# A change to a kernel

A Trainium2 kernel in Tile. Each change is traced through the code before it is run; then its result is given, and at the end why.

## The inputs

From the reference program:

~~~python
D_MODEL = 2048
BATCH = 1
SEQ = 256
DEPTH = 1
GLA_HEADS = 4
GLA_KEY_DIM = D_MODEL // 2
GLA_VAL_DIM = D_MODEL
GLA_HEAD_K = GLA_KEY_DIM // GLA_HEADS
GLA_HEAD_V = GLA_VAL_DIM // GLA_HEADS
GK_RANK = 16
GATE_LOGIT_NORMALIZER = 16.0
GLA_CHUNK = 64
DIFF_HEAD_DIM = 64
DIFF_HEADS = D_MODEL // (2 * DIFF_HEAD_DIM)
DIFF_QK_DIM = DIFF_HEADS * 2 * DIFF_HEAD_DIM
DIFF_VAL_DIM = DIFF_HEADS * 2 * DIFF_HEAD_DIM
Q_BLOCK = 128
SPLIT_SIZES = (
    GLA_KEY_DIM,
    GLA_KEY_DIM,
    GLA_VAL_DIM,
    GLA_VAL_DIM,
    GK_RANK,
    DIFF_QK_DIM,
    DIFF_QK_DIM,
    DIFF_VAL_DIM,
    DIFF_VAL_DIM,
    D_MODEL,
    D_MODEL,
)
N_IN = 4 * GLA_KEY_DIM // 2 + 2 * GLA_VAL_DIM + GK_RANK + 2 * DIFF_QK_DIM + 2 * DIFF_VAL_DIM + 2 * D_MODEL
EPS = 1e-6
kernel_name = "gla_diffattn_gated_hybrid"
_drawn_inputs = setup_inputs
def setup_inputs(seed: int = 0) -> dict:
    key = jax.random.key(seed)
    ks = jax.random.split(key, 13)
    f32 = jnp.float32
    x = jax.random.normal(ks[0], (BATCH, SEQ, D_MODEL), f32)
    pre_norm_g = 1.0 + 0.02 * jax.random.normal(ks[1], (DEPTH, D_MODEL), f32)
    post_norm_g = 1.0 + 0.02 * jax.random.normal(ks[2], (DEPTH, D_MODEL), f32)
    w_in = jax.random.normal(ks[3], (DEPTH, D_MODEL, N_IN), f32) * D_MODEL ** -0.5
    gla_gk_w2 = jax.random.normal(ks[4], (DEPTH, GK_RANK, GLA_KEY_DIM), f32) * GK_RANK ** -0.5
    gla_gk_b = 0.1 * jax.random.normal(ks[5], (DEPTH, GLA_KEY_DIM), f32)
    gla_norm_g = 1.0 + 0.02 * jax.random.normal(ks[6], (DEPTH, GLA_HEAD_V), f32)
    diff_lambda = 0.1 * jax.random.normal(ks[7], (DEPTH, 4, DIFF_HEAD_DIM), f32)
    diff_norm_g = 1.0 + 0.02 * jax.random.normal(ks[8], (DEPTH, 2 * DIFF_HEAD_DIM), f32)
    w_branch_a = jax.random.normal(ks[9], (DEPTH, GLA_VAL_DIM, D_MODEL), f32) * GLA_VAL_DIM ** -0.5
    w_branch_b = jax.random.normal(ks[10], (DEPTH, DIFF_VAL_DIM, D_MODEL), f32) * DIFF_VAL_DIM ** -0.5
    w_out = jax.random.normal(ks[11], (DEPTH, D_MODEL, D_MODEL), f32) * D_MODEL ** -0.5
    return {"x": x, "pre_norm_g": pre_norm_g, "post_norm_g": post_norm_g, "w_in": w_in,
            "gla_gk_w2": gla_gk_w2, "gla_gk_b": gla_gk_b, "gla_norm_g": gla_norm_g,
            "diff_lambda": diff_lambda, "diff_norm_g": diff_norm_g,
            "w_branch_a": w_branch_a, "w_branch_b": w_branch_b, "w_out": w_out}
def setup_inputs(seed=0):
    import zlib
    import numpy as np
    out = dict(_drawn_inputs(seed))
    spreads = {}
    factors = {}
    for name, (base, spread) in spreads.items():
        noise = np.random.default_rng([zlib.crc32(name.encode()), seed]).standard_normal(out[name].shape)
        drawn = base * np.exp(spread * noise) if base else spread * noise
        out[name] = __import__('jax').numpy.asarray(drawn.astype(out[name].dtype))
    for name, factor in factors.items():
        out[name] = (out[name] * factor).astype(out[name].dtype)
    return out
~~~

## The kernel

This version passes the check below.

~~~python
from contextlib import ExitStack
import concourse.bass as bass
from concourse import mybir
from concourse._compat import with_exitstack
F32 = mybir.dt.float32
F32R = mybir.dt.float32r
BF16 = mybir.dt.bfloat16
U8 = mybir.dt.uint8
AF = mybir.ActivationFunctionType
ALU = mybir.AluOpType
AX = mybir.AxisListType
P = 128
D = 2048
S = 256
KT = D // P
EPS = 1e-6
LAM_INIT = 0.2
LEVELS = (1, 2, 4, 8, 16, 32, 64)
VG = (416, 416, 416, 416, 400)
RANK = 16
AHEAD = 4
WARM = 8
def chunk_plan():
    plan = []
    at = 0
    for g, n in enumerate(VG):
        lr = RANK if g == 0 else 0
        plan.append((f"v{g}", "tok", "w_in", ([(6144, RANK)] if lr else []) + [(2048 + at, n - lr if lr else n)]))
        at += n - lr
    for hf in range(2):
        for name, base in (("k", 1024), ("q", 0)):
            for c in range(4):
                plan.append((f"{name}{hf}{c}", "chan", "w_in", [(base + 512 * hf + P * c, P)]))
    for g in range(4):
        plan.append((f"ag{g}", "tok", "w_in", [(4096 + 512 * g, 512)]))
    o = 6144 + RANK
    def heads(g):
        plan.append((f"dv{g}", "tok", "w_in", [(o + 4096 + 512 * g, 512)]))
        plan.append((f"bg{g}", "tok", "w_in", [(o + 6144 + 512 * g, 512)]))
        for pair in range(2):
            for n, name in enumerate(("dq", "dk")):
                for c in (2 * pair, 2 * pair + 1):
                    plan.append((f"{name}{g}{c}", "chan", "w_in", [(o + 2048 * n + 512 * g + P * c, P)]))
    def gate(br, f):
        plan.append((f"m{br}{f}", "chan", "w_in", [(o + 8192 + 2048 * br + P * f, P)]))
    def branch(br, f):
        plan.append((f"y{br}{f}", "chan", ("w_branch_a", "w_branch_b")[br], [(P * f, P)]))
    heads(0)
    heads(1)
    for f in range(KT):
        gate(0, f)
        branch(0, f)
    heads(2)
    heads(3)
    for f in range(KT):
        gate(1, f)
    for f in range(KT):
        branch(1, f)
    for g in range(4):
        plan.append((f"o{g}", "tok", "w_out", [(512 * g, 512)]))
    return plan
@with_exitstack
def hybrid_kernel(ctx: ExitStack, tc, xt, xn, preg, postg, w, w2, gkb, glag, lamv, diffg, ident_d, causal_d, lmask_d, out):
    nc = tc.nc
    pe, act, dve, pool, sp = nc.tensor, nc.scalar, nc.vector, nc.gpsimd, nc.sync
    const = ctx.enter_context(tc.tile_pool(name="const", bufs=1))
    wpool = ctx.enter_context(tc.tile_pool(name="wpool", bufs=3))
    big = ctx.enter_context(tc.tile_pool(name="big", bufs=32))
    small = ctx.enter_context(tc.tile_pool(name="small", bufs=2))
    psum = ctx.enter_context(tc.tile_pool(name="psum", bufs=4, space=bass.MemoryType.PSUM))
    count = [0]
    def u(shape, name, dtype=F32):
        count[0] += 1
        return big.tile(shape, dtype, tag="u", name=f"{name}_{count[0]}")
    def sm(shape, name, dtype=F32, bufs=2):
        count[0] += 1
        return small.tile(shape, dtype, tag=name, name=f"{name}_{count[0]}", bufs=bufs)
    def t2(shape, name):
        count[0] += 1
        return small.tile(shape, F32, tag="t2", name=f"{name}_{count[0]}", bufs=8)
    def ps(tag):
        count[0] += 1
        return psum.tile([P, 512], F32, tag=tag, name=f"{tag}_{count[0]}")
    def f32(ap):
        return ap.bitcast(F32)
    plan = chunk_plan()
    halves = []
    off = 0
    for key, kind, _, cols in plan:
        n = sum(c for _, c in cols)
        size = (4 if kind == "tok" else KT) * n
        for _ in range(KT // 4 if kind == "tok" else 1):
            halves += [(key, off, size, 0), (key, off, size, 1)]
            off += size * P
    ready = {}
    emitted = [0]
    raws = {}
    def emit_half():
        j = emitted[0]
        emitted[0] += 1
        key, at, size, h = halves[j]
        if h == 0:
            raws[at] = wpool.tile([P, 2048], F32, tag="raw", name=f"raw_{at}")
        raw = raws[at]
        src = w[at : at + P * size].rearrange("(p n) -> p n", p=P)
        n = size // 2
        fine = 2 if j == 0 else 1
        if h == 0:
            if j < 8:
                load_x(j)
            for a, b in ((0, n // 2), (n // 2, n), (n, size)) if j == 0 else ((0, n), (n, size)) if j < 8 else ((0, size),):
                sp.dma_start(raw[:, a:b], src[:, a:b])
            if j < 8:
                load_x(j + 1)
        if j < 8:
            prep_x(2 * j)
            if j:
                prep_x(2 * j + 1)
                square_x(j)
        if key == "o3" and j + 1 < len(halves):
            hi_t, lo_t = u([P, 1024], "keep", F32R), u([P, 1024], "keep", F32R)
        else:
            hi_t = wpool.tile([P, 1024], F32R, tag="hi", name=f"hi_{j}")
            lo_t = wpool.tile([P, 1024], F32R, tag="lo", name=f"lo_{j}")
        for i in range(fine):
            a, b = n * i // fine, n * (i + 1) // fine
            r = raw[:, n * h + a : n * h + b]
            act.activation(hi_t[:, a:b], r, AF.Copy)
            dve.tensor_tensor(out=lo_t[:, a:b], in0=r, in1=f32(hi_t[:, a:b]), op=ALU.subtract)
            if j == 0 and i == 0:
                prep_x(1)
                square_x(0)
        ready[j] = (key, hi_t, lo_t)
    used = [0]
    def take(key):
        j = used[0]
        used[0] += 1
        while emitted[0] < min(j + 1 + AHEAD, len(halves)):
            emit_half()
        name, hi, lo = ready.pop(j)
        assert name == key, (name, key)
        return hi, lo
    xh = [u([P, 4, S], "xh", F32R) for _ in range(4)]
    xl = [u([P, 4, S], "xl", F32R) for _ in range(4)]
    preg_s = const.tile([P, KT], F32, name="preg_s")
    pool.dma_start(preg_s, preg)
    act.preload_act_table_set("natural_log_exp_and_others")
    xraw = [u([P, 4, S], "xraw") for _ in range(4)]
    def load_x(i):
        sp.dma_start(xraw[i // 2][:, 2 * (i % 2) : 2 * (i % 2) + 2, :], xt[:, 2 * i : 2 * i + 2, :])
    def prep_x(kt):
        i, j = kt // 4, kt % 4
        src = xraw[i][:, j, :]
        g = preg_s[:, kt : kt + 1]
        hi = xh[i][:, j, :]
        act.activation(hi, src, AF.Copy, scale=g)
        dve.scalar_tensor_tensor(out=xl[i][:, j, :], in0=src, scalar=g, in1=f32(hi), op0=ALU.mult, op1=ALU.subtract)
    ssum = t2([P, 512], "ssum")
    def square_x(i):
        src = xraw[i // 2][:, 2 * (i % 2) : 2 * (i % 2) + 2, :].rearrange("p a t -> p (a t)")
        t = t2([P, 512], "xsq") if i else ssum
        act.activation(t, src, AF.Square)
        if i:
            pool.tensor_tensor(out=ssum, in0=ssum, in1=t, op=ALU.add)
    ident = const.tile([P, P], F32, name="ident")
    causal = const.tile([P, 3, P], F32, name="causal")
    lmask = const.tile([P, len(LEVELS) + 2, S], U8, name="lmask")
    w2_raw = u([P, 1024], "w2_raw")
    w2_s = u([P, 1024], "w2_s", F32R)
    pool.memset(w2_raw, 0.0)
    gkb_s = const.tile([P, 8], F32, name="gkb_s")
    glag_s = const.tile([P, 4], F32, name="glag_s")
    diffg_s = const.tile([P, 1], F32, name="diffg_s")
    lam_s = sm([P, 4, 64], "lam_s", bufs=1)
    def load_constants():
        for i in range(4):
            sp.dma_start(w2_raw[32 * i : 32 * i + RANK, :], w2)
        sp.dma_start(ident, ident_d)
        for t, src in ((gkb_s, gkb), (glag_s, glag), (diffg_s, diffg), (causal, causal_d)):
            sp.dma_start(t, src)
        sp.dma_start(lam_s, lamv.partition_broadcast(P))
        yield
        for n in range(0, len(LEVELS) + 2, 4):
            m = min(4, len(LEVELS) + 2 - n)
            t = u([P, 4, S], "lmask")
            sp.dma_start(t[:, :m, :], lmask_d[:, n : n + m, :])
            pool.tensor_copy(lmask[:, n : n + m, :], t[:, :m, :])
            yield
    ones = const.tile([P, P], F32, name="ones")
    dve.memset(ones, 1.0)
    warm = ps("bg")
    for _ in range(WARM):
        pe.matmul(warm[:, :P], ones, ones, start=True, stop=True)
    rstd = const.tile([P, 2], F32, name="rstd")
    half_rstd = const.tile([P, 2], F32, name="half_rstd")
    rstd_bc = const.tile([P, S], F32, name="rstd_bc")
    neg_lam = const.tile([P, 1], F32, name="neg_lam")
    neg_half = const.tile([P, 8], F32, name="neg_half")
    pool.memset(neg_half, -0.5)
    def rsqrt(dst, src):
        pool.tensor_tensor(out=dst, in0=src, in1=neg_half[:, : src.free_size()], op=ALU.pow)
    def norm():
        bank = ps("bg")
        for b in range(2):
            for i in range(2):
                c = S * i + P * b
                pe.matmul(bank[:, 2 * b : 2 * b + 2], ssum[:, c : c + P], ones[:, :2], start=i == 0, stop=i == 1)
        tot = sm([P, 2], "ssq2", bufs=1)
        dve.tensor_scalar(out=tot, in0=bank[:, :4].rearrange("p (b i) -> p b i", b=2)[:, :, 0], scalar1=1.0 / D, scalar2=EPS, op0=ALU.mult, op1=ALU.add)
        rsqrt(rstd, tot)
        dve.tensor_scalar(out=half_rstd, in0=rstd, scalar1=0.5, scalar2=None, op0=ALU.mult)
    def norm_row():
        bank = ps("bg")
        for b in range(2):
            diag = sm([P, P], "diag")
            dve.tensor_scalar(out=diag, in0=ident, scalar1=rstd[:, b : b + 1], scalar2=None, op0=ALU.mult)
            pe.matmul(bank[:, P * b : P * b + P], ones, diag, start=True, stop=True)
        dve.tensor_copy(rstd_bc, bank[:, :S])
    def lam():
        prod = sm([P, 2, 64], "lamp", bufs=1)
        for i in range(2):
            dve.tensor_tensor(out=prod[:, i, :], in0=lam_s[:, 2 * i, :], in1=lam_s[:, 2 * i + 1, :], op=ALU.mult)
        dots = sm([P, 2], "lamd", bufs=1)
        dve.tensor_reduce(out=dots, in_=prod, op=ALU.add, axis=AX.X)
        act.activation(dots, dots, AF.Exp)
        dve.tensor_scalar(out=neg_lam, in0=dots[:, 1:2], scalar1=dots[:, 0:1], scalar2=-LAM_INIT, op0=ALU.subtract, op1=ALU.add)
        dve.tensor_scalar(out=diffg_s, in0=diffg_s, scalar1=1.0 - LAM_INIT, scalar2=None, op0=ALU.mult)
    def x_ops(kt):
        return xh[kt // 4][:, kt % 4, :], xl[kt // 4][:, kt % 4, :]
    tasks = []
    DONE = object()
    latest = [None]
    def pump(n=1):
        with tc.issue_after(latest[0]):
            for task in tasks[:n]:
                if next(task, DONE) is DONE:
                    tasks.remove(task)
    def product(out, pairs, first, last):
        for n, (lhs, rhs) in enumerate(pairs):
            i = pe.matmul(out, lhs, rhs, start=first and n == 0, stop=last and n == len(pairs) - 1)
        return i.ins
    def token_major(key, n, ops, step=1):
        banks = [ps("mm"), ps("mm")]
        for q in range(8):
            hi, lo = take(key)
            for j in range(2):
                kt = 2 * q + j
                wh, wl = hi[:, n * j : n * j + n], lo[:, n * j : n * j + n]
                ah, al = ops(kt)
                for b in range(2):
                    t = slice(P * b, P * b + P)
                    latest[0] = product(banks[b][:, :n], ((ah[:, t], wh), (ah[:, t], wl), (al[:, t], wh)), kt == 0, kt == KT - 1)
            if q % 2:
                pump(step)
        return banks
    def channel_major(key, ops):
        o = ps("mm")[:, :S]
        for h in range(2):
            hi, lo = take(key)
            for j in range(8):
                kt = 8 * h + j
                wh, wl = hi[:, P * j : P * j + P], lo[:, P * j : P * j + P]
                ah, al = ops(kt)
                latest[0] = product(o, ((wh, ah), (wh, al), (wl, ah)), kt == 0, kt == KT - 1)
        return o
    def gate(bank, b, dst):
        t = t2([P, 512], "tanh")
        act.activation(t, bank, AF.Tanh, scale=half_rstd[:, b : b + 1])
        dve.scalar_tensor_tensor(out=dst, in0=t, scalar=1.0, in1=bank, op0=ALU.add, op1=ALU.mult)
    def split_out(bank, hi, lo, gain):
        act.activation(hi, bank, AF.Copy, scale=gain)
        dve.scalar_tensor_tensor(out=lo, in0=bank, scalar=gain, in1=f32(hi), op0=ALU.mult, op1=ALU.subtract)
    vh = [u([P, 2, 512], "vh", F32R) for _ in range(4)]
    vl = [u([P, 2, 512], "vl", F32R) for _ in range(4)]
    lr = const.tile([P, 2, P], F32, name="lr")
    pool.memset(lr, 0.0)
    gp = [u([P, 2, 4, P], "gp") for _ in range(2)]
    def forget_gate():
        bank = ps("bg")
        for b in range(2):
            pe.transpose(bank[:, P * b : P * b + P], lr[:, b, :], ident)
        top = t2([P, 512], "lrh").bitcast(F32R)
        lrt = sm([P, S], "lrt", F32R, bufs=1)
        act.activation(top[:, :S], bank[:, :S], AF.Copy)
        for i in (0, 64):
            act.activation(lrt[i : i + 32, :], bank[i : i + 32, :S], AF.Copy)
            r = slice(i + 32, i + 64)
            dve.tensor_tensor(out=lrt[r, :], in0=bank[r, :S], in1=f32(top[r, :S]), op=ALU.subtract)
        top = u([P, 1024], "w2h", F32R)
        r = slice(64, P)
        act.activation(w2_s[:64, :], w2_raw[:64, :], AF.Copy)
        act.activation(top[r, :], w2_raw[r, :], AF.Copy)
        dve.tensor_tensor(out=w2_s[r, :], in0=w2_raw[r, :], in1=f32(top[r, :]), op=ALU.subtract)
        yield
        for hf in range(2):
            for c in range(2):
                bank = ps("bg")
                for i in range(2):
                    ct = 4 * hf + 2 * c + i
                    o = bank[:, S * i : S * i + S]
                    pe.matmul(o, w2_s[:, P * ct : P * ct + P], lrt, start=True, stop=True)
                for i in range(2):
                    ct = 4 * hf + 2 * c + i
                    act.activation(gp[hf][:, :, 2 * c + i, :], bank[:, S * i : S * i + S].rearrange("p (b t) -> p b t", b=2), AF.Identity, bias=gkb_s[:, ct : ct + 1])
            yield
        e = [u([P, 1024], "e") for _ in range(2)]
        z = [t.rearrange("p b c t -> p (b c t)") for t in gp]
        for hf in range(2):
            act.activation(e[hf], z[hf], AF.Abs)
            yield
            act.activation(e[hf], e[hf], AF.Exp, scale=-1.0)
            yield
        for hf in range(2):
            act.activation(e[hf], e[hf], AF.Ln, bias=1.0)
        for hf in range(2):
            yield
            dve.scalar_tensor_tensor(out=z[hf], in0=z[hf], scalar=0.0, in1=e[hf], op0=ALU.min, op1=ALU.subtract)
    def evacuate(start, banks, n, lo):
        c0 = start
        while lo < n:
            h, c = c0 // 512, c0 % 512
            m = min(n - lo, 512 - c)
            for b in range(2):
                src, r = banks[b][:, lo : lo + m], rstd[:, b : b + 1]
                hi = vh[h][:, b, c : c + m]
                act.activation(hi, src, AF.Copy, scale=r)
                dve.scalar_tensor_tensor(out=vl[h][:, b, c : c + m], in0=src, scalar=r, in1=f32(hi), op0=ALU.mult, op1=ALU.subtract)
            lo += m
            c0 += m
    start = 0
    for g, n in enumerate(VG):
        if g == 1:
            tasks.append(load_constants())
        banks = token_major(f"v{g}", n, x_ops)
        if g == 0:
            norm()
            for b in range(2):
                for i in range(4):
                    act.activation(lr[:, b, 32 * i : 32 * i + RANK], banks[b][:, :RANK], AF.Copy, scale=rstd[:, b : b + 1])
            evacuate(0, banks, n, RANK)
            start = n - RANK
        else:
            evacuate(start, banks, n, 0)
            start += n
            if g == 2:
                with tc.issue_after(latest[0]):
                    norm_row()
                lam()
                tasks.append(forget_gate())
    att = [None, None]
    def view(t, off, *dims):
        base = t[:, 0:1] if len(t.shape) == 2 else t.rearrange("p a b c -> p (a b c)")[:, 0:1]
        return bass.AP(base.tensor, base.offset + off, [list(base.ap[0])] + [list(d) for d in dims])
    def gla_scores(hf, q, k):
        pre = gp[hf]
        suf = u([P, 2, 4, P], "suf")
        pool.memset(suf, 0.0)
        aall = u([P, 3, 2, P], "att")
        a = aall[:, :2]
        pool.memset(a, 0.0)
        bank = ps("bg")
        for b in range(2):
            for h in range(2):
                o = bank[:, P * (2 * b + h) : P * (2 * b + h) + P]
                for i in range(2):
                    pe.matmul(o, k[:, b, 2 * h + i, :], q[:, b, 2 * h + i, :], start=i == 0, stop=i == 1)
        dve.copy_predicated(a.rearrange("p b h t -> p (b h t)"), lmask[:, 7:9, :].rearrange("p a t -> p (a t)"), bank)
        yield
        for n, m in enumerate(LEVELS):
            segs = 256 // m
            late = ((512 - m, 2), (2 * m, segs), (1, m))
            early = ((512 + m, 2), (2 * m, segs), (1, m))
            xq = t2([P, 512], "xq")
            xk = t2([P, 512], "xk")
            xqv = xq.rearrange("p (b s m) -> p b s m", b=2, m=m)
            xkv = view(xk, 0, (m, 2), (2 * m, segs), (1, m))
            act.activation(xqv, view(pre, m, *late), AF.Exp, scale=1.0 / 16.0)
            dve.tensor_tensor(out=xqv, in0=xqv, in1=view(q, m, *late), op=ALU.mult)
            if m == 1:
                pool.tensor_copy(xkv, view(k, 0, *early))
            else:
                act.activation(xkv, view(suf, 0, *early), AF.Exp, scale=1.0 / 16.0)
                dve.tensor_tensor(out=xkv, in0=xkv, in1=view(k, 0, *early), op=ALU.mult)
            dve.tensor_tensor(out=view(suf, 0, *early), in0=view(suf, 0, *early), in1=view(pre, 2 * m - 1, (513 - 2 * m, 2), (2 * m, segs), (0, m)), op=ALU.add)
            dve.tensor_tensor(out=view(pre, m, *late), in0=view(pre, m, *late), in1=view(pre, m - 1, (513, 2), (2 * m, segs), (0, m)), op=ALU.add)
            yield
            bank = ps("bg")
            for h in range(2):
                o = bank[:, :S].rearrange("p (b h t) -> p b h t", b=2, h=2)[:, :, h, :]
                for i in range(2):
                    c = 2 * h + i
                    pe.matmul(o, xk[:, P * c : P * c + P], xq.rearrange("p (b c t) -> p b c t", b=2, c=4)[:, :, c, :], start=i == 0, stop=i == 1)
            dims = ((256 - m, 2), (2 * m, P // m), (1, m))
            dve.copy_predicated(view(aall, m, *dims), lmask[:, n, :].rearrange("p (b s m) -> p b s m", b=2, m=m), bank[:, :S].rearrange("p (b s m) -> p b s m", b=2, m=m))
            yield
        xq = t2([P, 512], "xq")
        xk = t2([P, 512], "xk")
        flat = "p c t -> p (c t)"
        act.activation(xq, pre[:, 1].rearrange(flat), AF.Exp, scale=1.0 / 16.0)
        dve.tensor_tensor(out=xq, in0=xq, in1=q[:, 1].rearrange(flat), op=ALU.mult)
        act.activation(xk, suf[:, 0].rearrange(flat), AF.Exp, scale=1.0 / 16.0)
        dve.tensor_tensor(out=xk, in0=xk, in1=k[:, 0].rearrange(flat), op=ALU.mult)
        yield
        bank = ps("bg")
        for h in range(2):
            for i in range(2):
                c = slice(P * (2 * h + i), P * (2 * h + i) + P)
                pe.matmul(bank[:, P * h : P * h + P], xk[:, c], xq[:, c], start=i == 0, stop=i == 1)
        act.activation(aall[:, 2].rearrange(flat), bank[:, :S], AF.Copy)
        ah, al = u([P, 3, 2, P], "ath", F32R), u([P, 3, 2, P], "atl", F32R)
        att[hf] = ah, al
        act.activation(ah, aall, AF.Copy)
        dve.tensor_tensor(out=al, in0=aall, in1=f32(ah), op=ALU.subtract)
        yield
    for hf in range(2):
        ts = {}
        for name in ("k", "q"):
            ts[name] = u([P, 2, 4, P], name)
            for c in range(4):
                o = channel_major(f"{name}{hf}{c}", x_ops).rearrange("p (b t) -> p b t", b=2)
                bc = rstd_bc.rearrange("p (b t) -> p b t", b=2)
                if name == "k":
                    dve.tensor_tensor(out=ts[name][:, :, c, :], in0=o, in1=bc, op=ALU.mult)
                else:
                    dve.scalar_tensor_tensor(out=ts[name][:, :, c, :], in0=o, scalar=1.0 / 16.0, in1=bc, op0=ALU.mult, op1=ALU.mult)
                pump(1)
        tasks.append(gla_scores(hf, ts["q"], ts["k"]))
    oah = [u([P, 2, 2, S], "oah", F32R) for _ in range(4)]
    oal = [u([P, 2, 2, S], "oal", F32R) for _ in range(4)]
    def gla_out(hf, gates):
        og = []
        for h in range(2):
            (ah, al), xh_, xl_ = att[hf], vh[2 * hf + h], vl[2 * hf + h]
            banks = [ps("bg"), ps("bg")]
            trio = lambda i, b: ((ah[:, i, h, :], xh_[:, b, :]), (ah[:, i, h, :], xl_[:, b, :]), (al[:, i, h, :], xh_[:, b, :]))
            product(banks[0], trio(0, 0), True, True)
            product(banks[1], trio(2, 0), True, False)
            product(banks[1], trio(1, 1), False, True)
            ssq = sm([P, 2], "gssq")
            junk = sm([P, 512], "junk", BF16, bufs=1)
            for b in range(2):
                act.activation(junk, banks[b], AF.Square, accum_out=ssq[:, b : b + 1])
            dve.tensor_scalar(out=ssq, in0=ssq, scalar1=1.0 / 512.0, scalar2=EPS, op0=ALU.mult, op1=ALU.add)
            rsqrt(ssq, ssq)
            dve.tensor_tensor(out=ssq, in0=ssq, in1=half_rstd, op=ALU.mult)
            o = gates[h]
            for b in range(2):
                dve.scalar_tensor_tensor(out=o[:, b, :], in0=banks[b], scalar=ssq[:, b : b + 1], in1=o[:, b, :], op0=ALU.mult, op1=ALU.mult)
            og.append(o)
            yield
        for j in range(4):
            bank = ps("bg")
            for h in range(2):
                for b in range(2):
                    pe.transpose(bank[:, P * (2 * h + b) : P * (2 * h + b) + P], og[h][:, b, P * j : P * j + P], ident)
            i = 2 * hf + j // 2
            hi = oah[i][:, j % 2].rearrange("p h t -> p (h t)")
            lo = oal[i][:, j % 2].rearrange("p h t -> p (h t)")
            split_out(bank, hi, lo, glag_s[:, j : j + 1])
            if j % 2:
                yield
    gates = []
    for g in range(4):
        banks = token_major(f"ag{g}", 512, x_ops)
        t = u([P, 2, 512], "ua")
        for b in range(2):
            gate(banks[b], b, t[:, b, :])
        gates.append(t)
        if g % 2:
            tasks.append(gla_out(g // 2, gates[g - 1 :]))
    obh, obl = [], []
    def diff_split(tq, tk):
        q2, kh, kl = u([P, 2, 2, S], "q2", F32R), u([P, 2, 2, S], "kh", F32R), u([P, 2, S], "kl", F32R)
        for m in range(2):
            own, other = slice(64 * m, 64 * m + 64), slice(64 - 64 * m, P - 64 * m)
            act.activation(q2[own, m], tq[own], AF.Copy)
            dve.tensor_tensor(out=q2[other, m], in0=tq[own], in1=f32(q2[own, m]), op=ALU.subtract)
            act.activation(kh[own, m], tk[own], AF.Copy)
            act.activation(kh[other, m], tk[own], AF.Copy)
            dve.tensor_tensor(out=kl[own], in0=tk[own], in1=f32(kh[own, m]), op=ALU.subtract)
        return q2, kh, kl
    def diff_pair(g, pair, tq, tk, vv, uu):
        oh, ol = obh[g], obl[g]
        q2, kh, kl = diff_split(tq, tk)
        cm = causal.rearrange("p a t -> p (a t)")
        cuts = ((0, P), (P, 3 * P))
        yield
        yield
        for h in (2 * pair, 2 * pair + 1):
            i2 = h % 2
            prob = [t2([P, 384], f"prob{m}") for m in range(2)]
            mx = sm([P, 4], "mx", bufs=3)
            z = sm([P, 4], "z", bufs=3)
            banks = [ps("bg"), ps("bg")]
            for b in range(2):
                lo, up = cuts[b]
                t, n = slice(P * b, P * b + P), up - lo
                for m in range(2):
                    pe.matmul(banks[m][:, lo:up], q2[:, m, i2, t], kh[:, m, i2, :n], start=True, stop=False)
                for m in range(2):
                    r = slice(64 * m, 64 * m + 64)
                    pe.matmul(banks[m][:, lo:up], q2[r, m, i2, t], kl[r, i2, :n], start=False, stop=True)
            for m in range(2):
                for b in range(2):
                    lo, up = cuts[b]
                    dve.tensor_tensor_reduce(out=prob[m][:, lo:up], in0=banks[m][:, lo:up], in1=cm[:, lo:up], scale=1.0, scalar=-3e38, op0=ALU.add, op1=ALU.max, accum_out=mx[:, 2 * m + b : 2 * m + b + 1])
            dve.tensor_scalar(out=mx, in0=mx, scalar1=-0.125, scalar2=None, op0=ALU.mult)
            for m in range(2):
                for b in range(2):
                    lo, up = cuts[b]
                    i = 2 * m + b
                    act.activation(prob[m][:, lo:up], prob[m][:, lo:up], AF.Exp, scale=0.125, bias=mx[:, i : i + 1], accum_out=z[:, i : i + 1])
            yield
            c = sm([P, 2], "c", bufs=2)
            dve.reciprocal(out=c, in_=z[:, 2:4])
            dve.scalar_tensor_tensor(out=c, in0=z[:, 0:2], scalar=neg_lam, in1=c, op0=ALU.mult, op1=ALU.mult)
            for b in range(2):
                lo, up = cuts[b]
                dve.scalar_tensor_tensor(out=prob[0][:, lo:up], in0=prob[1][:, lo:up], scalar=c[:, b : b + 1], in1=prob[0][:, lo:up], op0=ALU.mult, op1=ALU.add)
            yield
            bank = ps("bg")
            for i in range(3):
                pe.transpose(bank[:, P * i : P * i + P], prob[0][:, P * i : P * i + P], ident)
            wt = t2([P, 384], "wt")
            act.activation(wt, bank[:, :384], AF.Copy)
            yield
            if h % 2 == 0:
                og = t2([P, 2, 2, P], "ogb")
            bank = ps("bg")
            hv = slice(P * h, P * h + P)
            pe.matmul(bank[:, :P], wt[:, :P], vv[:, 0, hv], start=True, stop=True)
            pe.matmul(bank[:, P : 2 * P], wt[:, P : 2 * P], vv[:, 0, hv], start=True, stop=False)
            pe.matmul(bank[:, P : 2 * P], wt[:, 2 * P :], vv[:, 1, hv], start=False, stop=True)
            ssq = sm([P, 2], "dssq", bufs=2)
            junk = sm([P, P], "junkd", BF16, bufs=1)
            for b in range(2):
                act.activation(junk, bank[:, P * b : P * b + P], AF.Square, accum_out=ssq[:, b : b + 1])
            e = sm([P, 2], "de", bufs=2)
            dve.scalar_tensor_tensor(out=e, in0=z[:, 0:2], scalar=EPS, in1=z[:, 0:2], op0=ALU.mult, op1=ALU.mult)
            dve.scalar_tensor_tensor(out=e, in0=ssq, scalar=1.0 / 128.0, in1=e, op0=ALU.mult, op1=ALU.add)
            rsqrt(e, e)
            dve.tensor_tensor(out=e, in0=e, in1=half_rstd, op=ALU.mult)
            for b in range(2):
                dve.scalar_tensor_tensor(out=og[:, h % 2, b, :], in0=bank[:, P * b : P * b + P], scalar=e[:, b : b + 1], in1=uu[:, b, hv], op0=ALU.mult, op1=ALU.mult)
            yield
        bank = ps("bg")
        for i in range(2):
            for b in range(2):
                pe.transpose(bank[:, P * (2 * i + b) : P * (2 * i + b) + P], og[:, i, b, :], ident)
        hi = oh[:, 2 * pair : 2 * pair + 2, :].rearrange("p h t -> p (h t)")
        lo = ol[:, 2 * pair : 2 * pair + 2, :].rearrange("p h t -> p (h t)")
        split_out(bank, hi, lo, diffg_s)
        yield
    def diff_heads(g):
        banks = token_major(f"dv{g}", 512, x_ops)
        vv = u([P, 2, 512], "dv")
        for b in range(2):
            act.activation(vv[:, b, :], banks[b], AF.Copy, scale=rstd[:, b : b + 1])
        banks = token_major(f"bg{g}", 512, x_ops)
        uu = u([P, 2, 512], "ub")
        for b in range(2):
            gate(banks[b], b, uu[:, b, :])
        obh.append(u([P, 4, S], "obh", F32R))
        obl.append(u([P, 4, S], "obl", F32R))
        for pair in range(2):
            ts = []
            for name in ("dq", "dk"):
                t = t2([P, 2, S], name)
                for c in range(2):
                    o = channel_major(f"{name}{g}{2 * pair + c}", x_ops)
                    dve.tensor_tensor(out=t[:, c, :], in0=o, in1=rstd_bc, op=ALU.mult)
                    pump(1)
                ts.append(t)
            tasks.append(diff_pair(g, pair, ts[0], ts[1], vv, uu))
    def a_ops(kt):
        h, j = kt // 4, kt % 4
        i = 2 * (h // 2) + j // 2
        return oah[i][:, j % 2, h % 2, :], oal[i][:, j % 2, h % 2, :]
    def b_ops(kt):
        return obh[kt // 4][:, kt % 4, :], obl[kt // 4][:, kt % 4, :]
    def merge_gate(br, f, dst):
        o = channel_major(f"m{br}{f}", x_ops)
        dve.tensor_tensor(out=dst, in0=o, in1=rstd_bc, op=ALU.mult)
        act.activation(dst, dst, AF.Tanh, scale=0.5)
    diff_heads(0)
    diff_heads(1)
    part = [u([P, 4, S], "part") for _ in range(4)]
    for f in range(KT):
        t = sm([P, S], "mgate", bufs=3)
        merge_gate(0, f, t)
        pump(1)
        o = channel_major(f"y0{f}", a_ops)
        dve.scalar_tensor_tensor(out=part[f // 4][:, f % 4, :], in0=t, scalar=1.0, in1=o, op0=ALU.add, op1=ALU.mult)
        pump(1)
    diff_heads(2)
    diff_heads(3)
    gb = [u([P, 4, S], "gateb") for _ in range(4)]
    for f in range(KT):
        merge_gate(1, f, gb[f // 4][:, f % 4, :])
        pump(2)
    while tasks:
        pump()
    mh = [u([P, 4, S], "mh", F32R) for _ in range(4)]
    ml = [u([P, 4, S], "ml", F32R) for _ in range(4)]
    for f in range(KT):
        o = channel_major(f"y1{f}", b_ops)
        i, j = f // 4, f % 4
        t = gb[i][:, j, :]
        dve.scalar_tensor_tensor(out=t, in0=t, scalar=1.0, in1=o, op0=ALU.add, op1=ALU.mult)
        dve.tensor_tensor(out=t, in0=t, in1=part[i][:, j, :], op=ALU.add)
        hi = mh[i][:, j, :]
        act.activation(hi, t, AF.Copy, scale=0.5)
        dve.scalar_tensor_tensor(out=ml[i][:, j, :], in0=t, scalar=0.5, in1=f32(hi), op0=ALU.mult, op1=ALU.subtract)
    pg = [u([P, 1024], "pg") for _ in range(2)]
    for i in range(2):
        sp.dma_start(pg[i], postg[1024 * i : 1024 * i + 1024].partition_broadcast(P))
    xres = []
    for b in range(2):
        xres.append([])
        for i in range(2):
            t = u([P, 1024], "xres")
            sp.dma_start(t, xn[P * b : P * b + P, 1024 * i : 1024 * i + 1024])
            xres[b].append(t)
    yg = [[u([P, 1024], "yg") for _ in range(2)] for _ in range(2)]
    ssq = sm([P, 2, 5], "ossq", bufs=1)
    def m_ops(kt):
        return mh[kt // 4][:, kt % 4, :], ml[kt // 4][:, kt % 4, :]
    def square(b, bank, n, i):
        junk = sm([P, 512], "junk", BF16, bufs=1)
        act.activation(junk[:, :n], bank, AF.Square, accum_out=ssq[:, b, i : i + 1])
    def gain(b, bank, lo, n):
        c = slice(lo % 1024, lo % 1024 + n)
        dve.tensor_tensor(out=yg[b][lo // 1024][:, c], in0=bank, in1=pg[lo // 1024][:, c], op=ALU.mult)
    def subtotal(b, parts):
        r = sm([P, 1], "or", bufs=2)
        dve.tensor_reduce(out=r, in_=ssq[:, b, :parts], op=ALU.add, axis=AX.X)
        dve.tensor_scalar(out=r, in0=r, scalar1=1.0 / D, scalar2=EPS, op0=ALU.mult, op1=ALU.add)
        return r
    def last_part(b, bank, lo, n, i, r):
        square(b, bank, n, i)
        dve.scalar_tensor_tensor(out=r, in0=ssq[:, b, i : i + 1], scalar=1.0 / D, in1=r, op0=ALU.mult, op1=ALU.add)
        rsqrt(r, r)
        gain(b, bank, lo, n)
        for lo, up, mixed, queue in ((0, 512, False, sp), (512, 1024, False, act), (1024, 1536, False, sp), (1536, 2048, False, act)):
            c = slice(lo % 1024, lo % 1024 + up - lo)
            t, x = yg[b][lo // 1024][:, c], xres[b][lo // 1024][:, c]
            if mixed:
                act.activation(t, t, AF.Copy, scale=r)
                pool.tensor_tensor(out=t, in0=t, in1=x, op=ALU.add)
            else:
                dve.scalar_tensor_tensor(out=t, in0=t, scalar=r, in1=x, op0=ALU.mult, op1=ALU.add)
            queue.dma_start(out[P * b : P * b + P, lo:up], t)
    for g in range(3):
        banks = token_major(f"o{g}", 512, m_ops)
        for b in range(2):
            square(b, banks[b], 512, g)
            gain(b, banks[b], 512 * g, 512)
    bank = ps("mm")
    kept = []
    for q in range(8):
        kept.append(take("o3"))
        for j in range(2):
            wh, wl = (t[:, 512 * j : 512 * j + 512] for t in kept[q])
            ah, al = (t[:, :P] for t in m_ops(2 * q + j))
            product(bank, ((ah, wh), (ah, wl), (al, wh)), q + j == 0, q == 7 and j == 1)
    last_part(0, bank, 1536, 512, 3, subtotal(0, 3))
    for c in range(2):
        bank = ps("mm")
        for kt in range(KT):
            lo = 512 * (kt % 2) + 256 * c
            wh, wl = (t[:, lo : lo + 256] for t in kept[kt // 2])
            ah, al = (t[:, P:] for t in m_ops(kt))
            product(bank[:, :256], ((ah, wh), (ah, wl), (al, wh)), kt == 0, kt == KT - 1)
        if c == 0:
            square(1, bank[:, :256], 256, 3)
            gain(1, bank[:, :256], 1536, 256)
            r = subtotal(1, 4)
        else:
            last_part(1, bank[:, :256], 1792, 256, 4, r)
def kernel(**inputs):
    import numpy as np
    import concourse.bacc as bacc
    import concourse.tile as tile
    from concourse.bass_utils import run_bass_kernel_spmd
    a = {n: np.asarray(x) for n, x in inputs.items()}
    f = np.float32
    flip = lambda t: np.concatenate([t[:P], t[P:][::-1]], axis=0)
    x = flip(a["x"][0])
    mats = {n: a[n][0] for n in ("w_in", "w_branch_a", "w_branch_b", "w_out")}
    pieces = []
    for _, kind, src, cols in chunk_plan():
        m = np.concatenate([mats[src][:, c : c + n] for c, n in cols], axis=1) if len(cols) > 1 else mats[src][:, cols[0][0] : cols[0][0] + cols[0][1]]
        n = m.shape[1]
        t = m.reshape(KT, P, n).transpose(1, 0, 2)
        for q in range(4) if kind == "tok" else (None,):
            s = t if q is None else t[:, 4 * q : 4 * q + 4]
            pieces.append(np.ascontiguousarray(s).reshape(-1))
    w = np.concatenate(pieces)
    i = np.arange(P)
    low = i[None, :] <= i[:, None]
    causal = np.stack([np.where(low, 0.0, -1e30), np.zeros((P, P)), np.where(low.T, 0.0, -1e30)], axis=1).astype(f)
    lmask = np.zeros((P, len(LEVELS) + 2, S), f)
    for n, m in enumerate(LEVELS):
        for b in range(2):
            for c, t in enumerate(t for t in range(P) if (t // m) % 2 == 1 - b):
                ok = i // m == t // m + (1 if b else -1)
                for h in range(2):
                    lmask[:, n, 128 * b + 64 * h + c] = ok
    eye = np.eye(P, dtype=f)
    for r in range(2):
        lmask[:, len(LEVELS) + r] = np.concatenate([eye, eye], axis=1)
    arrays = {
        "xt": np.ascontiguousarray(x.T.reshape(KT, P, S).transpose(1, 0, 2)),
        "xn": np.ascontiguousarray(x),
        "preg": np.ascontiguousarray(a["pre_norm_g"][0].reshape(KT, P).T),
        "postg": np.ascontiguousarray(a["post_norm_g"][0]),
        "w": w,
        "w2": np.ascontiguousarray(a["gla_gk_w2"][0]),
        "gkb": np.ascontiguousarray(a["gla_gk_b"][0].reshape(8, P).T),
        "glag": np.ascontiguousarray(a["gla_norm_g"][0].reshape(4, P).T),
        "lamv": np.ascontiguousarray(a["diff_lambda"][0]),
        "diffg": np.ascontiguousarray(a["diff_norm_g"][0].reshape(P, 1)),
        "ident": np.eye(P, dtype=f),
        "causal": causal,
        "lmask": lmask,
    }
    nc = bacc.Bacc("TRN2", target_bir_lowering=False, num_devices=1)
    args = [nc.dram_tensor(f"in_{n}_dram", v.shape, mybir.dt.from_np(v.dtype), kind="ExternalInput").ap() for n, v in arrays.items()]
    args.append(nc.dram_tensor("out_0_dram", (S, D), F32, kind="ExternalOutput").ap())
    with tile.TileContext(nc) as tc:
        hybrid_kernel(tc, *args)
    r = run_bass_kernel_spmd(nc, [{f"in_{n}_dram": v for n, v in arrays.items()}], core_ids=[0])
    return flip(r.results[0]["out_0_dram"]).reshape(1, S, D)
~~~

## The check

Each version is built for the chip and then run in the instruction-level simulator with its race detector on. The run must end, and the outputs must be finite and agree with the reference within bounds. A version can fail by a data race, a semaphore race, a deadlock, NaN or inf, wrong values, a read of memory that it has not written, or a refusal by the build. The simulator fills memory that was never written with NaN and refuses most reads of bytes that still belong to an earlier tile. Tile gives a tile its slot at its first write; tiles of one tag take their slots in the order in which the code first writes them, while other ready work may be reordered; a deadlock over slots is found when the kernel is built.

## Change 1, to the kernel above

~~~diff
--- before.py
+++ after.py
@@ -272,9 +272,11 @@
         dve.scalar_tensor_tensor(out=lo, in0=bank, scalar=gain, in1=f32(hi), op0=ALU.mult, op1=ALU.subtract)
     vh = [u([P, 2, 512], "vh", F32R) for _ in range(4)]
     vl = [u([P, 2, 512], "vl", F32R) for _ in range(4)]
-    lr = const.tile([P, 2, P], F32, name="lr")
+    lr = u([P, 2, P], "lr")
     pool.memset(lr, 0.0)
     gp = [u([P, 2, 4, P], "gp") for _ in range(2)]
+    ones_r = const.tile([P, P], F32R, name="ones_r")
+    act.activation(ones_r, ones, AF.Copy)
     def forget_gate():
         bank = ps("bg")
         for b in range(2):
@@ -354,30 +356,38 @@
     def gla_scores(hf, q, k):
         pre = gp[hf]
         suf = u([P, 2, 4, P], "suf")
-        pool.memset(suf, 0.0)
         aall = u([P, 3, 2, P], "att")
         a = aall[:, :2]
-        pool.memset(a, 0.0)
-        bank = ps("bg")
-        for b in range(2):
-            for h in range(2):
-                o = bank[:, P * (2 * b + h) : P * (2 * b + h) + P]
-                for i in range(2):
-                    pe.matmul(o, k[:, b, 2 * h + i, :], q[:, b, 2 * h + i, :], start=i == 0, stop=i == 1)
-        dve.copy_predicated(a.rearrange("p b h t -> p (b h t)"), lmask[:, 7:9, :].rearrange("p a t -> p (a t)"), bank)
+        ah, al = u([P, 3, 2, P], "ath", F32R), u([P, 3, 2, P], "atl", F32R)
+        att[hf] = ah, al
+        flat3 = "p a h t -> p (a h t)"
+        es, eh, el = aall.rearrange(flat3), ah.rearrange(flat3), al.rearrange(flat3)
+        pairs = "p (g i t) -> p g i t"
+        def add_pairs(dst, src, n):
+            dst = dst.rearrange("p (g t) -> p g t", t=n)
+            src = src.rearrange(pairs, i=2, t=n)
+            pool.tensor_tensor(out=dst, in0=src[:, :, 0, :], in1=src[:, :, 1, :], op=ALU.add)
+        pool.tensor_tensor(out=suf, in0=q, in1=k, op=ALU.mult)
+        add_pairs(es[:, :512], suf.rearrange("p b c t -> p (b c t)"), P)
+        pool.memset(suf, 0.0)
         yield
         for n, m in enumerate(LEVELS):
             segs = 256 // m
             late = ((512 - m, 2), (2 * m, segs), (1, m))
             early = ((512 + m, 2), (2 * m, segs), (1, m))
             xq = t2([P, 512], "xq")
-            xk = t2([P, 512], "xk")
             xqv = xq.rearrange("p (b s m) -> p b s m", b=2, m=m)
-            xkv = view(xk, 0, (m, 2), (2 * m, segs), (1, m))
+            if m > 1:
+                xk = t2([P, 512], "xk")
+                xkv = view(xk, 0, (m, 2), (2 * m, segs), (1, m))
             act.activation(xqv, view(pre, m, *late), AF.Exp, scale=1.0 / 16.0)
             dve.tensor_tensor(out=xqv, in0=xqv, in1=view(q, m, *late), op=ALU.mult)
             if m == 1:
-                pool.tensor_copy(xkv, view(k, 0, *early))
+                pool.tensor_tensor(out=xqv, in0=xqv, in1=view(k, 0, *early), op=ALU.mult)
+                add_pairs(es[:, 512:], xq, 64)
+                act.activation(eh, es, AF.Copy)
+                dve.tensor_tensor(out=el, in0=es, in1=f32(eh), op=ALU.subtract)
+                pool.memset(a, 0.0)
             else:
                 act.activation(xkv, view(suf, 0, *early), AF.Exp, scale=1.0 / 16.0)
                 dve.tensor_tensor(out=xkv, in0=xkv, in1=view(k, 0, *early), op=ALU.mult)
@@ -385,11 +395,19 @@
             dve.tensor_tensor(out=view(pre, m, *late), in0=view(pre, m, *late), in1=view(pre, m - 1, (513, 2), (2 * m, segs), (0, m)), op=ALU.add)
             yield
             bank = ps("bg")
-            for h in range(2):
-                o = bank[:, :S].rearrange("p (b h t) -> p b h t", b=2, h=2)[:, :, h, :]
-                for i in range(2):
-                    c = 2 * h + i
-                    pe.matmul(o, xk[:, P * c : P * c + P], xq.rearrange("p (b c t) -> p b c t", b=2, c=4)[:, :, c, :], start=i == 0, stop=i == 1)
+            if m == 1:
+                yield
+                full = ps("bg")
+                for o, c in ((full, slice(0, 512)), (bank[:, :S], slice(512, 768))):
+                    pe.matmul(o, ones_r, eh[:, c], start=True, stop=False)
+                    pe.matmul(o, ones_r, el[:, c], start=False, stop=True)
+                dve.copy_predicated(a.rearrange("p b h t -> p (b h t)"), lmask[:, 7:9, :].rearrange("p a t -> p (a t)"), full)
+            else:
+                for h in range(2):
+                    o = bank[:, :S].rearrange("p (b h t) -> p b h t", b=2, h=2)[:, :, h, :]
+                    for i in range(2):
+                        c = 2 * h + i
+                        pe.matmul(o, xk[:, P * c : P * c + P], xq.rearrange("p (b c t) -> p b c t", b=2, c=4)[:, :, c, :], start=i == 0, stop=i == 1)
             dims = ((256 - m, 2), (2 * m, P // m), (1, m))
             dve.copy_predicated(view(aall, m, *dims), lmask[:, n, :].rearrange("p (b s m) -> p b s m", b=2, m=m), bank[:, :S].rearrange("p (b s m) -> p b s m", b=2, m=m))
             yield
@@ -407,8 +425,6 @@
                 c = slice(P * (2 * h + i), P * (2 * h + i) + P)
                 pe.matmul(bank[:, P * h : P * h + P], xk[:, c], xq[:, c], start=i == 0, stop=i == 1)
         act.activation(aall[:, 2].rearrange(flat), bank[:, :S], AF.Copy)
-        ah, al = u([P, 3, 2, P], "ath", F32R), u([P, 3, 2, P], "atl", F32R)
-        att[hf] = ah, al
         act.activation(ah, aall, AF.Copy)
         dve.tensor_tensor(out=al, in0=aall, in1=f32(ah), op=ALU.subtract)
         yield
~~~

### Trace

1. The diff, hunk by hunk.
 - `lr` moves from `const` to tag `u` (32 slots). `ones_r` (F32R, [128,128]) is added to `const` and written by ScalarE.
 - The start of `gla_scores` changes. `att[hf]` is set early, and `es`, `eh`, `el` are flat 768-column views of `aall`, `ah`, `al`. `suf` first holds `q*k` and is then zeroed. The diagonal matmuls in a `bg` bank go.
 - Level m=1 takes no `xk` from tag `t2` (8 slots). Its pair products go to `es[:, 512:]`, then to `eh`/`el`, and `a` is then zeroed.
 - The matmul part of m=1 gains one `yield`, a second bank `full`, and four matmuls with `ones_r`.
 - The late allocation of `ah`, `al` goes.

2. Are the new values right? `add_pairs(es[:, :512], ..., P)` views 1024 as (g=4, i=2, t=128), so g is (b,h) and i the two channel tiles. `ones_r` then puts each token's q·k on every partition, and the identity masks in rows 7:9 keep s=t. For m=1, `late` starts at 1 and 512 while `early` starts at 0 and 513, so neighbours are multiplied. 512 = (4,2,64) folds to 256, and mask row 0 selects the partner key. The algebra holds.

3. Is each byte written before it is read? `es[:, :512]` and `es[:, 512:]` are filled before `act.activation(eh, es, AF.Copy)`. `pool.memset(a, 0.0)` follows both readers in the code, and Tile orders that reuse. `suf` is multiplied, read and zeroed before any level uses it. `aall[:, 2]` is rewritten at the end. `ones` is set by `dve.memset(ones, 1.0)` before `ones_r` copies it.

4. Are the operands legal? GpSimd touches only SBUF in the added lines. `full` is 512 fp32, exactly one 2 KiB bank, and `bank` is another; the Trainium skill's PSUM page allows one bank per matmul output. Each group starts with `start=True` and ends before the next, and both operands are F32R. `bank` is named before the yield but first written after it, so it holds no slot meanwhile. Closed.

5. Is tag `u` over-full? Late in the second `gla_scores`: xh/xl 8, vh/vl 8, gp 1, first att pair 2, k/q 2, suf/att/ath/atl 4, gates 4, dv and ub 2, giving 31 of 32. Early, `lr` makes xh/xl 8 + xraw 4 + w2 2 + lr 1 + vh/vl 8 = 23, plus a few temporaries. It fits.

6. The extra `yield` shifts every later task, since `pump(1)` advances only `tasks[0]`. Advances per generator, including the one that ends it: `gla_scores` was 1+14+1+1 yields, so 18, and is now 19. `gla_out` takes 5. `diff_pair` takes 12: #1 split, #2 empty, #3 prob, #4 combine, #5 wt, #6 ogb, #7 prob for the second head, and so on. `forget_gate` (10) finishes within the 16 pumps of v3, v4 and the first k/q, so `gla_scores(0)` starts with the second k/q group.

7. Before the change: hf1 gives scores0 1-8, ag0 9-12, ag1 13-16, ag2 17-18 then scores1 1-2, ag3 3-6, dv0 7-10, bg0 11-14, first pair of heads(0) 15-18. Its second pair gives gla_out(0) 1-4. dv1 gives its end and gla_out(1) 1-3. bg1 gives 4-5 and then `diff_pair` 0.0 #1, #2. In heads(1) the channel pumps are #3 to #10.

8. After the change: ag2 gives 17-19 and scores1 1, ag3 2-5, dv0 6-9, bg0 10-13, first pair 14-17, second pair 18-19 and gla_out(0) 1-2. dv1 gives 3-5 and gla_out(1) 1. bg1 gives 2-5. So 0.0 #1 falls on the first channel of heads(1), and its eight pumps are #1 to #8: two later than before.

9. Does `t2` with `bufs=8` still hold? `dq`/`dk` of waiting pairs stay live until their own `diff_split`. Before: at #7 (after the first dq channel of pair 1.1) live are dq/dk 0.1 (2), dq/dk 1.0 (2), dq 1.1, ogb, prob0, prob1: 8. dk 1.1 is first written after #8, when prob1 is dead: 8 again. At #9 `wt` comes after the last read of prob0: 8. The passing code fits exactly.

10. After: #5 and #6 follow the two dq channels of pair 1.1. Then dk 1.1 is written by its first channel, and #7 follows. Live: dq/dk 0.1 (2), dq/dk 1.0 (2), dq 1.1, dk 1.1, ogb: 7. #7 runs `prob = [t2([P, 384], f"prob{m}") for m in range(2)]`; writing prob0 makes 8, and prob1 needs a ninth slot. The `wt` and prob tiles of the first head are already counted out.

11. Can a slot be freed by reordering? ogb waits for the second head's result, which needs prob1. dq/dk 0.1 are released by `diff_split` of pair 0.1, which writes new `u` tiles q2, kh, kl. In code order those follow the first writes of `obh[0]`, `obl[0]`, in the `split_out` that ends pair 0.0, and that depends on prob1. Since tiles of one tag are first written in code order, q2 cannot pass them. The `dq`/`dk` of 1.0 and 1.1 are read later still. The wait is circular.

12. Remaining places: `gla_out` still ends before the first `a_ops`, and the task list empties during bg2, so the shift vanishes afterwards. No value or race fault turned up in the new lines.

13. Ranking: the arithmetic and accesses of the new diagonal hold, but the added yield delays `diff_pair` by two pumps, and tag `t2` then needs nine live tiles in eight slots during heads(1). The cycle does not depend on timing. The forecast is a slot deadlock found at build.

Verdict before the run: it deadlocks (chance of passing: 8 in 100).

### Result

The version deadlocked.

~~~text
DeadlockException: Deadlock detected!
Tile prob1_255_4516 (needed by I-4531, InstCustomDveAnt from kernel.py::522) is waiting for a slot of tag 't2' of pool 'small' (bufs=8); all of that tag's slots are held by dk_189_3483, dk_232_4162, dk_252_4454, dq_185_3354, dq_226_4028, dq_242_4311, ogb_247_4438, prob0_254_4515.
Tile mm_327_5670 (needed by I-5677, InstMatmult from kernel.py::240) is waiting for a slot of tag 'mm' of pool 'psum' (bufs=4); all of that tag's slots are held by mm_299_5232, mm_313_5393, mm_319_5526, mm_325_5602.
Tile mgate_324_5601 (needed by I-5661, InstTensorTensor from kernel.py::599) is waiting for a slot of tag 'mgate' of pool 'small' (bufs=3); all of that tag's slots are held by mgate_295_5164, mgate_305_5308, mgate_315_5458.
Tile hi_201_5633 (needed by I-5635, InstActivation from kernel.py::128) is waiting for a slot of tag 'hi' of pool 'wpool' (bufs=3); all of that tag's slots are held by hi_198_5529, hi_199_5557, hi_200_5605.
Tile raw_25985024_5806 (needed by I-5807, InstDMACopy from kernel.py::112) is waiting for a slot of tag 'raw' of pool 'wpool' (bufs=3); all of that tag's slots are held by raw_25198592_5603, raw_25460736_5671, raw_25722880_5732.
If the tiles on a line above must be live at the same time, raise bufs= for their tag or give some of them another tag.
  line 746, in kernel: with tile.TileContext(nc) as tc:
~~~

## Trying a fix

Steps 6 to 11 hold: prob1_255 waits on tag t2, whose 8 slots are held by three dq, three dk, ogb_247 and prob0_254. The added `yield` before `full = ps("bg")` sets this off. Removing it restores 18 advances per `gla_scores` and that pump schedule, with no extra t2 slot.

~~~diff
--- before.py
+++ after.py
@@ -397,5 +397,4 @@
             bank = ps("bg")
             if m == 1:
-                yield
                 full = ps("bg")
                 for o, c in ((full, slice(0, 512)), (bank[:, :S], slice(512, 768))):
~~~

Each `gla_scores` again ends after 18 advances, so `diff_pair` 0.0 reaches #10 within heads(1), where t2 peaked at exactly 8 in the passing kernel. The m=1 matmuls now follow their products one pump sooner, which Tile's dependencies cover. The remaining risks are tag u, with `ath` and `atl` claimed early and 31 of 32 slots counted, and a value or build fault in the new diagonal that the deadlock hid; neither shows in the code. Chance of passing: 88 in 100.

The patched version passed the check.

The pass confirms that 18 advances per `gla_scores` let the build finish, and it also clears the new diagonal's values and early `ath`/`atl`, untested while the build stopped; the patched version was not run on a chip. The patch cures the fault. It gives up the extra pump between the m == 1 products and their matmuls. Dropping the `yield` after `pool.memset(suf, 0.0)` instead would give the same count, untried.

## Why change 1 failed

The check's statement decides the case: tiles of one tag are first written in code order, and a circle of slot waits is found when the kernel is built. Here every access that would free a slot either depends on `prob1` or writes a `u` tile whose turn comes after `obh[0]` and `obl[0]`, whose first writes depend on `prob1`, so no reordering frees one. Before the change nothing but the pump count protected these lines: in heads(1) the `dk` of pair 1.1 was first written after #8 of `diff_pair` 0.0, the advance in which the second head's `prob1` died, so eight slots just sufficed. Two pumps later in the schedule, that `dk` takes its slot before #7 writes `prob0` and `prob1`.

On a chip. The build stops while the instructions are being ordered, so no program exists and nothing reaches a chip.

The trace in hindsight. Steps 6 to 11 decided it and hold: the advance counts, the pump ledgers before and after, and the tally of live tiles against eight slots. Recounted, `gla_out` takes 5 advances, `diff_pair` 12 and `forget_gate` 10. In the failing version the 40 advances left after heads(1) meet 32 pumps in the f loop plus 8 in dv2 and bg2, as step 12 needs. Steps 2 to 4 were not run while the build stopped; the patched version, which keeps the new arithmetic, passed with it.

To carry over. When a change adds or removes a `yield` in a generator advanced by a shared pump, recount where every later task's advances fall against the tiles still waiting for it, and tally the live tiles of each fixed-size tag at the new positions.
